# A change to a kernel

A Trainium2 kernel in raw Bass. Each change is traced through the code before it is run; then its result is given, and at the end why.

## The inputs

From the reference program:

~~~python
D_MODEL = 1024
BATCH = 1
SEQ = 256
DEPTH = 1
DEC_BATCH = 8
DEC_SEQ = 1
PAST_LEN = 2048
PAGE_SIZE = 128
N_META = 16
CONV_WIDTH = 31
D_CONV = D_MODEL
N_RET_HEADS = 4
RET_DK = D_MODEL // N_RET_HEADS
RET_DV = 2 * RET_DK
D_QK = N_RET_HEADS * RET_DK
D_V = N_RET_HEADS * RET_DV
CHUNK = 128
ROPE_BASE = 10000.0
N_GROUPS = 4
EXPERTS_PER_GROUP = 4
N_EXPERTS = N_GROUPS * EXPERTS_PER_GROUP
TOP_K_INNER = 2
D_EXPERT = D_MODEL // 2
EPS = 1e-6
D_IN = 2 * D_CONV + 2 * D_QK + 2 * D_V + 2 * D_MODEL
kernel_name = 'hybrid_conv_retention_hmoe_step'
_drawn_inputs = setup_inputs
def setup_inputs(seed: int = 0) -> dict:
    key = jax.random.key(seed)
    ks = jax.random.split(key, 32)
    def nrm(k, shape, scale):
        return jax.random.normal(k, shape, jnp.float32) * scale
    L = DEPTH
    return {
        'x_prompt': nrm(ks[0], (BATCH, SEQ, D_MODEL), 1.0),
        'x_sample': nrm(ks[1], (DEC_BATCH, DEC_SEQ, D_MODEL), 1.0),
        'state_ret': nrm(ks[2], (L, DEC_BATCH, N_RET_HEADS, RET_DK, RET_DV), 0.5),
        'state_conv': nrm(ks[3], (L, DEC_BATCH, CONV_WIDTH - 1, D_CONV), 0.5),
        'meta_tokens': nrm(ks[4], (N_META, D_MODEL), 1.0),
        'norm_mix_g': 1.0 + nrm(ks[5], (L, D_MODEL), 0.02),
        'w_in': nrm(ks[6], (L, D_MODEL, D_IN), D_MODEL ** -0.5),
        'b_gates': nrm(ks[7], (L, 2 * D_MODEL), 0.02),
        'conv_w': nrm(ks[8], (L, CONV_WIDTH, D_CONV), CONV_WIDTH ** -0.5),
        'conv_b': nrm(ks[9], (L, D_CONV), 0.02),
        'conv_ln_g': 1.0 + nrm(ks[10], (L, D_CONV), 0.02),
        'conv_ln_b': nrm(ks[11], (L, D_CONV), 0.02),
        'w_conv_out': nrm(ks[12], (L, D_CONV, D_MODEL), D_CONV ** -0.5),
        'ret_gn_g': 1.0 + nrm(ks[13], (L, D_V), 0.02),
        'w_ret_out': nrm(ks[14], (L, D_V, D_MODEL), D_V ** -0.5),
        'w_o': nrm(ks[15], (L, D_MODEL, D_MODEL), D_MODEL ** -0.5),
        'norm_ffn_g': 1.0 + nrm(ks[16], (L, D_MODEL), 0.02),
        'w_coarse': nrm(ks[17], (L, D_MODEL, N_GROUPS), D_MODEL ** -0.5),
        'b_coarse': nrm(ks[18], (L, N_GROUPS), 0.01),
        'w_fine': nrm(ks[19], (L, D_MODEL, N_EXPERTS), D_MODEL ** -0.5),
        'b_fine': nrm(ks[20], (L, N_EXPERTS), 0.01),
        'w_gate_e': nrm(ks[21], (L, N_EXPERTS, D_MODEL, D_EXPERT), D_MODEL ** -0.5),
        'w_up_e': nrm(ks[22], (L, N_EXPERTS, D_MODEL, D_EXPERT), D_MODEL ** -0.5),
        'w_down_e': nrm(ks[23], (L, N_EXPERTS, D_EXPERT, D_MODEL), D_EXPERT ** -0.5),
        'norm_final_g': 1.0 + nrm(ks[24], (D_MODEL,), 0.02),
    }
def setup_inputs(seed=0):
    import zlib
    import numpy as np
    out = dict(_drawn_inputs(seed))
    spreads = {}
    factors = {'b_gates': 8.0,
     'conv_ln_g': 19.187,
     'conv_ln_b': 18.75,
     'ret_gn_g': 21.54,
     'b_coarse': 22.365,
     'b_fine': 31.529,
     'norm_final_g': 7.822,
     'norm_ffn_g': 5.113}
    for name, (base, spread) in spreads.items():
        noise = np.random.default_rng([zlib.crc32(name.encode()), seed]).standard_normal(out[name].shape)
        drawn = base * np.exp(spread * noise) if base else spread * noise
        out[name] = __import__('jax').numpy.asarray(drawn.astype(out[name].dtype))
    for name, factor in factors.items():
        out[name] = (out[name] * factor).astype(out[name].dtype)
    return out
~~~

## The kernel

This version passes the check below. Parts that the changes do not touch are left out, as marked.

~~~python
import concourse.bass as bass
from concourse import mybir
from contextlib import ExitStack
import numpy as np
D = 1024
KT = D // 128
SEQ, NMETA, NSAMP = 256, 16, 8
TP = NMETA + SEQ
T = TP + NSAMP
TOKENS = [(0, 128), (128, 128), (256, T - 256)]
ARRIVAL = (0, 2, 1)
NH, DK, DV = 4, 256, 512
# ... lines 13 to 19 left out
GAMMA = [1.0 - 2.0 ** (-5 - h) for h in range(NH)]
CAP = 128
N = T - NMETA
MT = [(0, 128), (128, 128), (256, N - 256)]
# ... lines 24 to 26 left out
WS = 3
RS = 5
ES = 4
# ... lines 30 to 35 stand in the diff
                  ("norm_ffn", 8), ("norm_final", 8)):
    PAR[_name] = _n
    _n += _k
# ... lines 39 to 41 left out
for _name, _k in (("ident", 128), ("eps", 1), ("cos", T), ("sin", T), ("mask", NH * TP), ("kdecay", 3 * NH),
# ... lines 43 to 49 left out
def laid_out_vectors(inputs):
    A = {n: np.asarray(a) for n, a in inputs.items()}
# ... lines 52 to 63 left out
def laid_out_tokens(inputs):
    A = {n: np.asarray(inputs[n]) for n in ("meta_tokens", "x_prompt", "x_sample")}
# ... lines 66 to 97 left out
    for tt, (t0, n) in enumerate(TOKENS):
# ... lines 99 to 124 left out
FIRST = {}
# ... lines 126 to 128 left out
STEP0 = FIRST["v"] + 5
# ... lines 130 to 170 left out
def _tiles():
    add = TILES.append
    for f in range(KT):
        add((("xt", f), "D"))
    for w in range(NMIX):
        u = UNITS[w]
        s, i = u
        if s == "ret":
            if i % 2:
                add((("m", w), "A"))
        elif s in ("q", "k", "v", "glu_b"):
            add((("m", w), "A"))
        elif s in ("gate_b", "glu_a", "cout", "wo"):
            add((("m", w), "D"))
        elif s in ("gate_a", "gret"):
            add((("m", w), "A"))
        if FIRST["v"] < w <= FIRST["v"] + 16:
# ... lines 188 to 194 stand in the diff
                add((("score", k // 4), "D"))
                add((("kt", k // 4, 0), "A"))
                add((("kt", k // 4, 1), "K"))
            if k < 16 and k % 4 == 1:
                for et in range(4):
                    add((("o", k // 4, et), "A"))
# ... lines 201 to 203 left out
            if k >= 5 and (k - 5) % 4 == 0 and k <= 17:
                add((("ot", (k - 5) // 4), "A"))
            if k >= 6 and (k - 6) % 4 == 0 and k <= 18:
                add((("gm", (k - 6) // 4), "D"))
            if k >= 7 and (k - 7) % 4 == 0 and k <= 19:
                add((("gv", (k - 7) // 4), "A"))
            if k in (20, 21):
                add((("ut", k - 20), "A"))
        if w == FIRST["wo"] + 4:
            for tt in range(3):
                add((("xk", 0, tt), "D"))
            add((("lg", 0), "D"))
        if w == LN_MEAN:
            add((("lm",), "D"))
        if w == LN_VAR:
            add((("lv",), "A"))
# ... lines 220 to 228 stand in the diff
                add((("pt", i), "D"))
        for hf in range(2):
            add((("xp", 0, hf, r), "D"))
        for e in range(NE + 1):
            if e < NE:
                add((("hg", e, r), "A"))
# ... lines 235 to 252 left out
_cnt = {"A": 0, "D": 0, "K": 0, "L": 0, "F": 0}
for _i, (_name, _f) in enumerate(TILES):
    _cnt[_f] += 1
    TILE[_name] = (_i, _f, _cnt[_f])
for _w, _u in enumerate(UNITS):
    UNIT_TILE[_w] = TILE[("m", _w | 1 if _u[0] == "ret" else _w)][0]
SLOT, BEFORE, _last = {}, {}, {}
for _w in range(len(UNITS)):
    SLOT[_w] = _w % WS
# ... lines 262 to 268 stand in the diff
    with ctx:
        def sb(name, shape, dt=f32):
            return ctx.enter_context(nc.sbuf_tensor(name, shape, dt))
        def sem(name):
            return ctx.enter_context(nc.semaphore(name))
# ... lines 274 to 294 left out
        with ExitStack() as mx:
            def mo(sets):
# ... lines 297 to 304 left out
                mx.enter_context(nc.sbuf_tensor(f"hold_{s[0][0]}", [128, most // 4], f32))
# ... lines 306 to 324 left out
        with ExitStack() as me:
            def mt(name, shape, dt=f32):
                return me.enter_context(nc.sbuf_tensor(name, shape, dt))
# ... lines 328 to 332 left out
            hs = KT * T * 4 * 2
# ... lines 334 to 346 left out
            room([ring_hi[0], ring_lo[0], ring_hi[1], ring_lo[1], Q], hs * 2)
            raw += [mt(f"raw{i}", [128, 2048]) for i in range(WS, RS)]
            xk = mt("xk", [128, 3, D])
# ... lines 350 to 353 left out
            pt = mt("pt", [128, 2, N], f32r)
            wslot = mt("wslot", [128, 2, NE])
            pl = mt("pl", [128, 2, 3])
# ... lines 357 to 362 stand in the diff
            yy[tt] = raw[raw_slot(NCM + YY_CHUNKS[n])][:, :].rearrange("p (c d) -> p c d", c=2)
        ring_hi[2], ring_lo[2] = w_hi[:, 1:3, :].rearrange("p a n -> p (a n)"), w_lo[:, 1:3, :].rearrange("p a n -> p (a n)")
        g_b, gf_b = Y[:, 0, :], xg[:, 0, :]
        h_hi, h_lo = RH["h_hi"], RH["h_lo"]
        v_tok, k_tok, k_two, P, osb, v_two = [R1[f"v_{h}"] for h in range(NH)], R1["k_tok"], R1["k_two"], R1["P"], R1["osb"], R1["v_two"]
# ... lines 368 to 372 left out
        S_more = xT[:, :, :].rearrange("p k n -> p (k n)")[:, 0:4 * DV].rearrange("p (s a e) -> p s a e", s=2, a=2)
# ... lines 374 to 390 left out
        x_in = [sem(f"x_in{i}") for i in range(3)]
        ident_in, con_in, vec_in, sc_in, xT_in = (sem(n) for n in ("ident_in", "con_in", "vec_in", "sc_in", "xT_in"))
        ones_ready = sem("ones_ready")
        table_ready, std0_ready, xs_ready = sem("table_ready"), sem("std0_ready"), sem("xs_ready")
        raw_in = [sem(f"raw_in{i}") for i in range(RS)]
        S_in = [sem(f"S_in{i}") for i in range(SLOTS)]
        S_stored = [sem(f"S_stored{i}") for i in range(SLOTS)]
# ... lines 398 to 403 stand in the diff
        act_freed, dve_freed = sem("act_freed"), sem("dve_freed")
        act_chain, dve_chain = sem("act_chain"), sem("dve_chain")
        S_used, S_scaled = sem("S_used"), sem("S_scaled")
        sig_ready, sq_ready, h_ready, hhi_ready, hlo_ready = (sem(n) for n in ("sig_ready", "sq_ready", "h_ready", "hhi_ready", "hlo_ready"))
        qk_ready, qm_ready, oc_ready, osq_ready, std_ready = (sem(n) for n in ("qk_ready", "qm_ready", "oc_ready", "osq_ready", "std_ready"))
        y_ready, yhi_ready, ylo_ready = sem("y_ready"), sem("yhi_ready"), sem("ylo_ready")
        m_ready, mhi_ready, mlo_ready = sem("m_ready"), sem("mhi_ready"), sem("mlo_ready")
        cc_ready, csq_ready, cz_ready, chi_ready, clo_ready, csig_ready = (sem(n) for n in ("cc_ready", "csq_ready", "cz_ready", "chi_ready", "clo_ready", "csig_ready"))
        conv_step, osb_ready, rot_ready, x2_ready = sem("conv_step"), sem("osb_ready"), sem("rot_ready"), sem("x2_ready")
        ex_ready, d_ready, member_ready, pos_ready = (sem(n) for n in ("ex_ready", "d_ready", "member_ready", "pos_ready"))
        ssq_ready, std2_ready, wrg_ready, h2_ready, A_ready = (sem(n) for n in (
            "ssq_ready", "std2_ready", "wrg_ready", "h2_ready", "A_ready"))
        idx_ready, half_used, xhi_ready, aThi_ready = (sem(n) for n in ("idx_ready", "half_used", "xhi_ready", "aThi_ready"))
        chunk_hi, chunk_lo = sem("chunk_hi"), sem("chunk_lo")
        h2_out, mcon_in, g_in, zero_ready, count_ready = (sem(n) for n in ("h2_out", "mcon_in", "g_in", "zero_ready", "count_ready"))
        xg_in = [sem(f"xg_in{i}") for i in range(2)]
        y_out = [sem(f"y_out{i}") for i in range(2)]
        yy_in = [sem(f"yy_in{i}") for i in range(3)]
        gf_in, csum_ready, csamp_done, ga_ready, cdev_ready, khi_ready, klo_ready = sem("gf_in"), sem("csum_ready"), sem("csamp_done"), sem("ga_ready"), sem("cdev_ready"), sem("khi_ready"), sem("klo_ready")
        zeroed, vw_ready, q_ready, yhi_last, ylo_last, fin_ready, sum_done = (sem(n) for n in (
            "zeroed", "vw_ready", "q_ready", "yhi_last", "ylo_last", "fin_ready", "sum_done"))
        fin_t, fin_y, fin_ssq, fin_std, fin_h = (sem(n) for n in ("fin_t", "fin_y", "fin_ssq", "fin_std", "fin_h"))
# ... lines 426 to 431 left out
        def bank(name):
            return banks[TILE[name][0] % BANKS]
        def seen(e, name):
            e.wait_ge(tile_ready, TILE[name][0] + 1)
        def evacuated(e, name):
            _, f, k = TILE[name]
            if f == "F":
                e.wait_ge(fin_y, 3)
            else:
                e.wait_ge({"A": act_freed, "D": dve_freed, "K": klo_ready, "L": ylo_last}[f], k)
# ... lines 442 to 485 left out
        def _(sp):
            for tt in ARRIVAL:
                t0, nt = TOKENS[tt]
                sp.dma_start(x_tok[0:nt, tt, :], L["tokens"][t0:t0 + nt]).then_inc(x_in[tt], 16)
            def load_weights(c):
                before = RAW_BEFORE[c]
                if before is None and c >= NCM:
                    sp.wait_ge(clo_ready, KT)
                elif before is not None:
                    if before < NCM:
                        sp.wait_ge(lo_ready, 2 * before + 2)
                    else:
# ... lines 498 to 508 stand in the diff
                for i in range(2):
                    sp.wait_ge(y_out[i], scattered(rd + 1))
                for n, tt in enumerate((2, 0, 1)):
                    t0, nt = MT[tt]
                    sp.wait_ge(chunk_lo, NCE * rd + (YY_CHUNKS[n] + 1 if not rd else NCE))
                    sp.dma_start(yy[tt][0:nt, :, :], YD[2 * t0:2 * (t0 + nt), :].rearrange("(t c) d -> t c d", c=2)).then_inc(yy_in[tt], 16)
            rows_back(0)
            def more(r):
                sp.wait_ge(sum_done, 3 * r)
# ... lines 518 to 520 left out
            later_rounds(sp, fullest(sp), more)
            seen(sp, ("xp", NE - 1, 1, 0))
            sp.dma_start(gf_b, L["norm_final"]).then_inc(gf_in, 16)
            for n, tt in enumerate((2, 0, 1)):
                sp.wait_ge(fin_h, 2 * n + 2)
                if tt == 2:
                    sp.dma_start(O["y_sample"][:, 0, :], xk[0:8, 2, :]).then_inc(y_stored, 16)
                else:
                    sp.dma_start(O["y_prompt"][0, tt * 128:(tt + 1) * 128], xk[:, tt, :]).then_inc(y_stored, 16)
# ... lines 530 to 536 stand in the diff
            pool.dma_start(stT[:, :, :], L["state_conv_t"]).then_inc(sc_in, 16)
            seen(pool, ("m", 0))
            pool.dma_start(O["conv_sample"][0, :, 0:CW - 2, :], A["state_conv"][0, :, 1:CW - 1, :]).then_inc(rows_stored, 16)
            def load(n):
                h, b = n // 8, n % 8
                src = A["state_ret"][0, b, h].rearrange("(t p) e -> p t e", p=128)
                pool.dma_start(state(n)[:, :, :], src).then_inc(S_in[n % SLOTS], 16)
            def store(n):
                h, b = n // 8, n % 8
                dst = O["ret_sample"][0, b, h].rearrange("(t p) e -> p t e", p=128)
# ... lines 547 to 552 left out
                load(n)
            def store_prompt(h):
                for dt in range(2):
# ... lines 556 to 569 stand in the diff
            pool.dma_start(xT[:, :, :], L["tokens_t"]).then_inc(xT_in, 16)
            evacuated(pool, ("ut", 1))
            ut = utok[0:PAD + NSAMP, :, :].rearrange("p a b -> p (a b)")
            pool.dma_start(O["conv_prompt"][0, 0], ut[0:PAD, :]).then_inc(rows_stored, 16)
            pool.dma_start(O["conv_sample"][0, :, CW - 2, :], ut[PAD:PAD + NSAMP, :]).then_inc(rows_stored, 16)
            pool.wait_ge(rows_stored, 16 * 3)
            pool.wait_ge(clo_ready, KT)
            pool.dma_start(mcon[:, :], C2).then_inc(mcon_in, 16)
            pool.dma_start(g_b, L["norm_ffn"]).then_inc(g_in, 16)
            for i in range(2):
                pool.memset(xg[:, i, :], 0.0).then_inc(zero_ready, 1)
            def clear_rows(rd):
                pool.wait_ge(zero_ready, 2 * rd + 2)
                for i in range(0, 2 * N, CAP):
                    k = min(CAP, 2 * N - i)
                    pool.dma_start(YD[i:i + k, :], xg[0:k, (i // CAP) % 2, :]).then_inc(zeroed, 16)
# ... lines 586 to 615 left out
        def _(act):
# ... lines 617 to 621 left out
            def hi(w):
# ... lines 623 to 627 left out
                    unit_used(act, BEFORE[w])
                act.activation(part_view(w_hi, w), raw_view(w), ACT.Copy).then_inc(hi_ready, 1)
            def hi_chunk(k):
# ... lines 631 to 636 stand in the diff
                for tt, (t0, nt) in enumerate(MT):
                    seen(act, ("xk", half, tt))
                    n_sq = 3 * half + tt
# ... lines 640 to 643 left out
                    act.activation(Y[0:nt, 1, 512 * (n_sq % 2):512 * (n_sq % 2) + 512], bank(("xk", half, tt))[0:nt, :], ACT.Square,
                                   accum_out=ssq2[0:nt, tt, half:half + 1]).then_inc(ssq_ready, 1)
            def free(ins):
                ins.then_inc(act_freed, 1)
            def scaled(n):
                act.wait_ge(S_in[n % SLOTS], 16 * (n // SLOTS + 1))
                v = state(n)[:, :, :].rearrange("p t e -> p (t e)")
                act.activation(v, v, ACT.Copy, scale=GAMMA[n // 8]).then_inc(S_scaled, 1)
            act.dma_start(con[:, 0:FIRST_CON], C[:, 0:FIRST_CON]).then_inc(ident_in, 16)
            act.dma_start(vec[:, :], L["vectors"]).then_inc(vec_in, 16)
# ... lines 654 to 662 left out
            act.dma_start(con[:, FIRST_CON:NCON], C[:, FIRST_CON:NCON]).then_inc(con_in, 16)
# ... lines 664 to 670 left out
            act.activation(pick[:, :], ident[0:80, 96:104], ACT.Copy).then_inc(pick_ready, 1)
            act.wait_ge(pick_ready, 1)
            act.activation(pick[0:24, :], ident[0:24, 16:24], ACT.Copy).then_inc(pick_ready, 1)
            act.activation(pick[32:56, :], ident[32:56, 48:56], ACT.Copy).then_inc(pick_ready, 1)
            for w in range(NMIX):
                s, i = UNITS[w]
                if w == FIRST["wo"]:
                    act.wait_ge(m_ready, KT)
                    act.activation(m_hi[:, KT - 1, OUT], yb[:, KT - 1, OUT], ACT.Copy).then_inc(mhi_ready, 1)
# ... lines 680 to 684 left out
                        act.activation(ln_sq[:, 4 * hf:4 * hf + 4, OUT], conv[:, 4 * hf:4 * hf + 4, OUT], ACT.Square).then_inc(csq_ready, 1)
                for f in [f for f in range(ET) if ON_AT[f] == w]:
                    if f == 0:
# ... lines 688 to 694 stand in the diff
                    act.activation(on_hi[:, f, OUT], oT[:, f, OUT], ACT.Copy).then_inc(yhi_ready, 1)
                if w > FIRST["cout"] and w < FIRST["cout"] + 8:
                    f = w - 1 - FIRST["cout"]
                    act.wait_ge(m_ready, f + 1)
                    act.activation(m_hi[:, f, OUT], yb[:, f, OUT], ACT.Copy).then_inc(mhi_ready, 1)
# ... lines 700 to 740 left out
                if w == FIRST["q"]:
                    act.wait_ge(con_in, 16)
                if FIRST["v"] < w <= FIRST["v"] + 16:
                    j = w - 1 - FIRST["v"]
                    seen(act, ("vt", j))
                    b = bank(("vt", j))
                    act.activation(v_tok[j // 4][:, 0:2, j % 4 * 128:(j % 4 + 1) * 128], b[:, 0:256].rearrange("p (t n) -> p t n", t=2), ACT.Copy)
                    free(act.activation(v_tok[j // 4][0:24, 2, j % 4 * 128:(j % 4 + 1) * 128], b[0:24, 256:384], ACT.Copy))
                if STEP0 <= w < STEP0 + STEPS:
                    k = w - STEP0
                    if k == 0:
# ... lines 752 to 758 stand in the diff
                            if h >= 1:
                                act.wait_ge(Sp_stored[dt], 16 * h)
# ... lines 761 to 766 stand in the diff
                                                 scale=kdecay[:, tt, h:h + 1])
                        free(ins)
                        seen(act, ("kt", h, 1))
                        for q in (32, 0):
                            act.activation(k_two[q:q + 16, :], bank(("kt", h, 1))[0:16, 0:DK], ACT.Copy,
# ... lines 772 to 775 left out
                        for q in (32, 0):
                            act.activation(P_two[q:q + 16, :], P[0:16, 416:432], ACT.Copy).then_inc(phi_ready, 1)
# ... lines 778 to 801 left out
                    if k >= 7 and (k - 7) % 4 == 0 and k <= 19:
# ... lines 803 to 805 left out
                            act.wait_ge(std_ready, h)
                        free(act.activation(rstd[:, OUT], bank(("gv", h))[:, OUT], ACT.Sqrt, bias=eps))
# ... lines 808 to 815 stand in the diff
                    h = (w - STEP0 + 1) // 4
                    evacuated(act, ("vt", 4 * h + 3))
                    if h == 0:
                        act.wait_ge(two_clear, 2)
                    if h >= 2:
                        seen(act, ("vb", 4 * h - 5, 1))
                        act.wait_ge(vlo_ready, h - 1)
                        seen(act, ("S", h - 2, 1))
                    act.activation(v_two[0:24, h % 2, :], v_tok[h][0:24, 2, :], ACT.Copy).then_inc(vhi_ready, 1)
                    act.activation(v_two[64:80, h % 2, :], v_tok[h][0:16, 2, :], ACT.Copy).then_inc(vhi_ready, 1)
                if STEP0 - 1 <= w < STEP0 + 15:
# ... lines 827 to 839 left out
                if LN_OUT < w <= LN_OUT + 4:
                    for f in range(2 * (w - LN_OUT - 1), 2 * (w - LN_OUT)):
                        act.wait_ge(csig_ready, f + 1)
                        act.activation(c_hi[:, f, OUT], ln_sq[:, f, OUT], ACT.Copy).then_inc(chi_ready, 1)
# ... lines 844 to 846 left out
                if w == FIRST["wo"] + 5:
# ... lines 848 to 851 left out
            act.activation(count_r[:, :], mcon[:, 0:256], ACT.Copy).then_inc(count_ready, 1)
            act.activation(warm[:, 1:2], eps[0:1, :], ACT.Sqrt)
            squares(1)
            act.wait_ge(std2_ready, 1)
            act.activation(rs2[:, :], rs2[:, :], ACT.Sqrt, scale=1.0 / D, bias=eps).then_inc(std2_ready, 1)
# ... lines 857 to 868 stand in the diff
                    act.activation(x_hi[:, e % 2, 4 * hf:4 * hf + 4, :],
                                   bank(("xp", e, hf, rd))[:, :].rearrange("p (k c) -> p k c", k=4), ACT.Copy).then_inc(xhi_ready, 1)
            def experts_act(rd):
# ... lines 872 to 880 left out
                for e in range(NE + 1):
# ... lines 882 to 891 left out
                    if e > 0:
# ... lines 893 to 895 left out
                        act.activation(aT_hi[:, :, :], bank(("tr", e - 1, rd))[:, :].rearrange("p (k c) -> p k c", k=4),
                                       ACT.Copy).then_inc(aThi_ready, 1)
# ... lines 898 to 922 left out
            for n, tt in enumerate((2, 0, 1)):
                nt = MT[tt][1]
                act.wait_ge(fin_y, n + 1)
                act.activation(yy[tt][0:nt, 0, :], xk[0:nt, tt, :], ACT.Square, accum_out=ssq2[0:nt, tt, 0:1]).then_inc(fin_ssq, 1)
# ... lines 927 to 930 left out
        def _(dve):
# ... lines 932 to 936 left out
            def free(ins):
                ins.then_inc(dve_freed, 1)
# ... lines 939 to 950 left out
                    free(dve.tensor_copy(xk[0:nt, tt, half * 512:(half + 1) * 512], bank(("xk", half, tt))[0:nt, :]))
            def gained(half, tt):
# ... lines 953 to 956 left out
                dve.tensor_tensor(h2[0:nt, tt, sl], src, g_b[0:nt, sl], ALU.mult).then_inc(h2_ready, 1)
# ... lines 958 to 1010 left out
            for w in range(NMIX):
                s, i = UNITS[w]
                if w == FIRST["wo"]:
                    dve.wait_ge(mhi_ready, KT)
                    dve.tensor_tensor(m_lo[:, KT - 1, OUT], yb[:, KT - 1, OUT], m_hi[:, KT - 1, OUT].bitcast(f32), ALU.subtract).then_inc(mlo_ready, 1)
# ... lines 1016 to 1021 stand in the diff
                    dve.wait_ge(mhi_ready, f + 1)
                    dve.tensor_tensor(m_lo[:, f, OUT], yb[:, f, OUT], m_hi[:, f, OUT].bitcast(f32), ALU.subtract).then_inc(mlo_ready, 1)
# ... lines 1024 to 1089 left out
                if w == FIRST["v"]:
                    dve.wait_ge(rot_ready, 8)
                    dve.memset(osb[:, :], 0.0)
                    dve.memset(k_two[:, :].bitcast(f32), 0.0).then_inc(two_clear, 1)
                    dve.memset(v_two[:, :, :].bitcast(f32), 0.0).then_inc(two_clear, 1)
# ... lines 1095 to 1099 left out
                if STEP0 <= w < STEP0 + STEPS:
                    k = w - STEP0
                    if k < 16 and k % 4 == 0:
                        h = k // 4
                        dve.wait_ge(vhi_ready, 2 * h + 1)
                        dve.tensor_tensor(v_two[32:56, h % 2, :], v_tok[h][0:24, 2, :], v_two[0:24, h % 2, :].bitcast(f32),
                                          ALU.subtract).then_inc(vlo_ready, 1)
# ... lines 1107 to 1126 left out
                    if k < 16 and k % 4 == 0:
                        h = k // 4
                        dve.wait_ge(khi_ready, 2 * h + 2)
                        dve.scalar_tensor_tensor(out=k_two[64:80, :], in0=bank(("kt", h, 1))[0:16, 0:DK], scalar=kdecay[0:16, 2, h:h + 1],
                                                 in1=k_two[0:16, :].bitcast(f32), op0=ALU.mult, op1=ALU.subtract).then_inc(klo_ready, 1)
# ... lines 1132 to 1310 left out
                free(dve.tensor_copy(pt[:, i, :], bank(("pt", i))[:, 0:N]))
# ... lines 1312 to 1369 left out
            def row_sum(rd, tt, part):
# ... lines 1371 to 1374 left out
                else:
                    dve.tensor_tensor(xk[0:nt, tt, :], xk[0:nt, tt, :], yy[tt][0:nt, 0, :], ALU.add).then_inc(sum_done, 1)
# ... lines 1377 to 1416 left out
        def _(pe):
            at = {"i": 0}
            def opened(name):
                i = TILE[name][0]
                assert i == at["i"], (name, TILES[at["i"]])
                at["i"] += 1
                if i >= BANKS:
                    evacuated(pe, TILES[i - BANKS][0])
                return banks[i % BANKS]
            def done(ins):
                ins.then_inc(tile_ready, 1)
# ... lines 1428 to 1447 left out
            for f in range(KT):
                b = opened(("xt", f))
                for n_tt, tt in enumerate(ARRIVAL):
                    t0, nt = TOKENS[tt]
# ... lines 1452 to 1457 left out
            def turn_over(n):
                for i in range(n):
                    pe.matmul(o_samp[:, :], ident, con[:, 0:512], start=i == 0, stop=i == n - 1)
# ... lines 1461 to 1489 left out
            for w in range(NMIX):
# ... lines 1491 to 1504 left out
                else:
# ... lines 1506 to 1515 left out
                    else:
                        done(passes(b[:, 0:T], w, 8, xh, xl))
                if w == FIRST["wo"] + 4:
                    evacuated(pe, ("m", w - 2))
                    to_tokens(0)
                if FIRST["v"] < w <= FIRST["v"] + 16:
                    j = w - 1 - FIRST["v"]
                    evacuated(pe, ("m", w - 1))
                    b = opened(("vt", j))
                    for tt, (t0, nt) in enumerate(TOKENS):
                        ins = pe.transpose(b[0:nt, tt * 128:tt * 128 + 128], vT[:, j % 2, t0:t0 + nt], ident)
# ... lines 1527 to 1533 stand in the diff
                        pe.wait_ge(vhi_ready, 2 * h + 2)
                        pe.wait_ge(vlo_ready, h + 1)
                        for dt in range(2):
                            b = opened(("S", h, dt))
                            for tt in range(2):
                                pe.matmul(b[:, :], k_tok[:, tt, dt * 128:(dt + 1) * 128], v_tok[h][:, tt, :], start=tt == 0, stop=False)
                            done(pe.matmul(b[:, :], k_two[:, dt * 128:(dt + 1) * 128], v_two[:, h % 2, :], start=False, stop=True))
                    if k < 16 and k % 4 == 0:
                        h = k // 4
                        pe.wait_ge(rot_ready, 8)
                        b = opened(("score", h))
# ... lines 1545 to 1562 left out
                    if k < 16 and k % 4 == 1:
# ... lines 1564 to 1566 left out
                        pe.wait_ge(vhi_ready, 2 * h + 2)
                        pe.wait_ge(vlo_ready, h + 1)
# ... lines 1569 to 1584 left out
                    if k < 16:
                        h = k // 4
                        for j in range(2):
                            smp = 2 * (k % 4) + j
                            b = opened(("vb", k, j))
                            pe.wait_ge(vhi_ready, 2 * h + 2)
                            pe.wait_ge(vlo_ready, h + 1)
# ... lines 1592 to 1614 left out
                    if k in (20, 21):
                        q = k - 20
                        evacuated(pe, ("m", FIRST["q"] - 1))
                        b = opened(("ut", q))
                        for f in range(4):
                            ins = pe.transpose(b[0:PAD + NSAMP, f * 128:(f + 1) * 128], u[:, 4 * q + f, TP:UW], ident)
                        done(ins)
                if w == LN_MEAN:
                    pe.wait_ge(csum_ready, 1)
                    b = opened(("lm",))
                    done(pe.matmul(b[:, OUT], cst("mean_d"), ln_sq[:, 0, OUT], start=True, stop=True))
                if w == LN_VAR:
                    pe.wait_ge(csum_ready, 2)
# ... lines 1628 to 1635 stand in the diff
            before, ones = count_r[:, 0:128], count_r[:, 128:256]
            for tt, (_, nt) in enumerate(MT):
                for k in range(tt + 1):
                    nk = MT[k][1]
                    lhs = before if k == tt else ones
                    pe.matmul(b[0:nt, tt * NE:(tt + 1) * NE], lhs[0:nk, 0:nt], member[0:nk, k, :], start=k == 0, stop=k == tt)
# ... lines 1642 to 1648 stand in the diff
                for c in range(2):
                    for tt, (_, nt) in enumerate(MT):
                        ins = pe.matmul(b[:, 0:2 * NE], A_[0:nt, c, tt, :], V_[0:nt, c, tt, :, :].rearrange("p v e -> p (v e)"),
                                        start=c == 0 and tt == 0, stop=c == 1 and tt == 2)
                done(ins)
            def weigh(rd):
                pe.wait_ge(vw_ready, 1)
                b = opened(("ws", rd))
                for c in range(2):
                    for tt, (_, nt) in enumerate(MT):
# ... lines 1659 to 1668 left out
            def last_part(i, tt, j):
                t0, nt = MT[tt]
# ... lines 1671 to 1675 left out
            def to_features(e, rd):
                pe.wait_ge(xg_in[e % 2], 16 * ((rd * NE + e) // 2 + 1))
                for hf in range(2):
# ... lines 1679 to 1682 left out
                    done(ins)
            def stream(out, chunk, rd, xh, xl, first, last):
# ... lines 1685 to 1687 left out
                for kk in range(4):
                    for j, (a, b) in enumerate(((xh, hi), (xl, hi), (xh, lo))):
                        ins = pe.matmul(out, a[:, kk, :], b[:, kk, :], start=first and kk == 0 and j == 0,
                                        stop=last and kk == 3 and j == 2)
                return ins
# ... lines 1693 to 1699 stand in the diff
                    turn_over(1)
                to_features(0, rd)
                if not rd:
                    turn_over(1)
                for e in range(NE + 1):
                    if e < NE:
                        evacuated(pe, ("xp", e, 1, rd))
                        b = opened(("hg", e, rd))
# ... lines 1708 to 1757 left out
def kernel(**inputs):
# ... lines 1759 to 1763 left out
    arrays, A, O = {}, {}, {}
    w = laid_out_weights({n: _np.asarray(inputs[n]) for n in _WEIGHTS})
    arrays["weights"] = w
    W = nc.dram_tensor("weights", w.shape, _mybir.dt.from_np(w.dtype), kind="ExternalInput").ap()
    for name in _INS:
        a = _np.ascontiguousarray(inputs[name])
        arrays[f"in_{name}"] = a
        A[name] = nc.dram_tensor(f"in_{name}", a.shape, _mybir.dt.from_np(a.dtype), kind="ExternalInput").ap()
    tokens = laid_out_tokens(inputs)
    state = _np.asarray(inputs["state_conv"])[0].reshape(NSAMP * PAD, D)
    L = {}
    for name, a in (("tokens", tokens), ("tokens_t", by_feature(tokens[NMETA:])), ("state_conv_t", by_feature(state)),
# ... lines 1776 to 1779 left out
        L[name] = nc.dram_tensor(name, a.shape, _mybir.dt.from_np(a.dtype), kind="ExternalInput").ap()
    c = constants()
    arrays["constants"] = c
    C = nc.dram_tensor("constants", c.shape, _mybir.dt.from_np(c.dtype), kind="ExternalInput").ap()
    for name, shape in _OUTS:
        O[name] = nc.dram_tensor(f"out_{name}", shape, _mybir.dt.float32, kind="ExternalOutput").ap()
    c2 = moe_constants()
    arrays["moe_constants"] = c2
# ... lines 1788 to 1793 stand in the diff
~~~

## The check

Each version is built for the chip and then run in the instruction-level simulator with its race detector on. The run must end, and the outputs must be finite and agree with the reference within bounds. A version can fail by a data race, a semaphore race, a deadlock, NaN or inf, wrong values, a read of memory that it has not written, or a refusal by the build. The simulator fills memory that was never written with NaN and refuses most reads of bytes that still belong to an earlier tile.

## Change 1, to the kernel above

~~~diff
--- before.py
+++ after.py
@@ -30,6 +30,7 @@
 LOOK = 3
 ABSENT = 2048
 LAST = (NE - 2, NE - 1)
+LATE = (2, 3)
 PAR = {}
 _n = 0
 for _name, _k in (("norm_mix", 8), ("b_gates", 16), ("conv_b", 8), ("ln_g", 8), ("ln_b", 8), ("gn_g", 16),
@@ -188,7 +189,7 @@
             add((("vt", w - 1 - FIRST["v"]), "A"))
         if STEP0 <= w < STEP0 + STEPS:
             k = w - STEP0
-            if 4 <= k <= 16 and k % 4 == 0:
+            if 4 <= k <= 16 and k % 4 == 0 and k // 4 - 1 not in LATE:
                 for dt in range(2):
                     add((("S", k // 4 - 1, dt), "A"))
             if k < 16 and k % 4 == 0:
@@ -220,9 +221,14 @@
     for tt in range(3):
         add((("xk", 1, tt), "A"))
     add((("lg", 1), "D"))
+    for dt in range(2):
+        add((("S", LATE[0], dt), "A"))
     add((("pos",), "D"))
+    add((("S", LATE[1], 0), "A"))
     for r in range(ROUNDS):
         add((("idx", r), "D"))
+        if r == 0:
+            add((("S", LATE[1], 1), "A"))
         add((("ws", r), "D"))
         if r == 0:
             for i in range(2):
@@ -262,7 +268,7 @@
     if SLOT[_w] in _last:
         BEFORE[_w] = _last[SLOT[_w]]
     _last[SLOT[_w]] = _w
-def build(nc, A, W, L, H2, YD, C, C2, O):
+def build(nc, A, W, L, H2, YD, LATER, C, C2, O):
     f32, f32r = mybir.dt.float32, mybir.dt.float32r
     ALU, ACT, AX = mybir.AluOpType, mybir.ActivationFunctionType, mybir.AxisListType
     ctx = ExitStack()
@@ -357,6 +363,13 @@
             count_r = mt("count_r", [128, 256], f32r)
         with ExitStack() as me:
             h2 = me.enter_context(nc.sbuf_tensor("h2", [128, 3, D], f32))
+        with ExitStack() as me:
+            me.enter_context(nc.sbuf_tensor("over_late", [128, 2 * hs // 4], f32))
+            v_late = me.enter_context(nc.sbuf_tensor("v_late", [128, 2, 2, DV], f32))
+            k_late = me.enter_context(nc.sbuf_tensor("k_late", [128, 2, 2, DK], f32))
+            v_late_two = me.enter_context(nc.sbuf_tensor("v_late_two", [80, 2, DV], f32r))
+        k_late_two = pt[0:80, :, :].rearrange("p a n -> p (a n)")[:, 0:2 * DK].rearrange("p (a d) -> p a d", a=2)
+        V_SP, K_SP, V2_SP, K2_SP = LATER
         YY_CHUNKS = (NCE - 5, NCE - 4, NCE - 3)
         yy = [None] * 3
         for n, tt in enumerate((2, 0, 1)):
@@ -398,6 +411,7 @@
         pick_ready, two_clear, vhi_ready, vlo_ready = sem("pick_ready"), sem("two_clear"), sem("vhi_ready"), sem("vlo_ready")
         phi_ready, plo_ready = sem("phi_ready"), sem("plo_ready")
         Sp_stored = [sem(f"Sp_stored{i}") for i in range(2)]
+        late_k, late_v, late_in, late_stored = sem("late_k"), sem("late_v"), [sem(f"late_in{i}") for i in range(2)], sem("late_stored")
         rows_stored, y_stored = sem("rows_stored"), sem("y_stored")
         hi_ready, lo_ready = sem("hi_ready"), sem("lo_ready")
         tile_ready = sem("tile_ready")
@@ -498,11 +512,46 @@
                         sp.wait_ge(chunk_lo, before - NCM + 1)
                 src = W[c if c < NCM else NCM + (c - NCM) % NCE]
                 sp.dma_start(raw[raw_slot(c)][:, :], src).then_inc(raw_in[raw_slot(c)], 16)
+            def keys_out(i):
+                h = LATE[i]
+                evacuated(sp, ("kt", h, 0))
+                evacuated(sp, ("kt", h, 1))
+                sp.dma_start(K_SP[i], k_tok[:, :, :]).then_inc(late_v if i else late_k, 16)
+                sp.dma_start(K2_SP[i], k_two[:, :].bitcast(f32)).then_inc(late_v if i else late_k, 16)
+            def values_out(i):
+                h = LATE[i]
+                evacuated(sp, ("vt", 4 * h + 3))
+                sp.dma_start(V_SP[i], v_tok[h][:, 0:2, :]).then_inc(late_v, 16)
+                sp.wait_ge(vhi_ready, 2 * h + 2)
+                sp.wait_ge(vlo_ready, h + 1)
+                sp.dma_start(V2_SP[i], v_two[:, h % 2, :].bitcast(f32)).then_inc(late_v, 16)
+            def late_back():
+                seen(sp, ("m", FIRST["gate_b"] - 1))
+                sp.wait_ge(rows_stored, 16 * 3)
+                sp.wait_ge(late_k, 16 * 2)
+                sp.wait_ge(late_v, 16 * 6)
+                for i in range(2):
+                    sp.dma_start(v_late[:, i], V_SP[i]).then_inc(late_in[i], 16)
+                    sp.dma_start(k_late[:, i], K_SP[i]).then_inc(late_in[i], 16)
+                    sp.dma_start(v_late_two[:, i, :].bitcast(f32), V2_SP[i]).then_inc(late_in[i], 16)
+                    sp.dma_start(k_late_two[:, i, :].bitcast(f32), K2_SP[i]).then_inc(late_in[i], 16)
             for c in range(NCM + RS + 2):
+                if c == (STEP0 + 10 + 7) // 2:
+                    keys_out(0)
+                    values_out(0)
+                if c == (STEP0 + 14 + 7) // 2:
+                    values_out(1)
+                    keys_out(1)
+                if c == (FIRST["gate_b"] + 4 + 7) // 2:
+                    late_back()
                 load_weights(c)
             for tt, (t0, nt) in enumerate(MT):
                 sp.wait_ge(h2_ready, 4 + tt)
                 sp.dma_start(H2[t0:t0 + nt, :], h2[0:nt, tt, :]).then_inc(h2_out, 16)
+            for i, h in enumerate(LATE):
+                for dt in range(2):
+                    evacuated(sp, ("S", h, dt))
+                    sp.dma_start(O["ret_prompt"][0, 0, h, dt * 128:(dt + 1) * 128, :], v_late[:, i, dt, :]).then_inc(late_stored, 16)
             for c in range(NCM + RS + 2, NCM + NCE):
                 load_weights(c)
             def rows_back(rd):
@@ -530,7 +579,8 @@
             sp.wait_ge(y_stored, 16 * 3)
             all_stored(sp)
             for i in range(2):
-                sp.wait_ge(Sp_stored[i], 16 * NH)
+                sp.wait_ge(Sp_stored[i], 16 * (NH - 2))
+            sp.wait_ge(late_stored, 16 * 4)
         @block.gpsimd
         def _(pool):
             pool.wait_ge(x_in[1], 16)
@@ -556,14 +606,13 @@
                     evacuated(pool, ("S", h, dt))
                     pool.dma_start(O["ret_prompt"][0, 0, h, dt * 128:(dt + 1) * 128, :], S_out[:, dt, :]).then_inc(Sp_stored[dt], 16)
             for n in range(32):
-                if n % 8 == 2 and n >= 10:
+                if n % 8 == 2 and n >= 10 and n // 8 - 1 not in LATE:
                     store_prompt(n // 8 - 1)
                 store(n)
                 if n >= 1 and n - 1 + SLOTS < 32:
                     pool.wait_ge(S_stored[(n - 1) % SLOTS], 16 * ((n - 1) // SLOTS + 1))
                     pool.wait_ge(S_used, n)
                     load(n - 1 + SLOTS)
-            store_prompt(NH - 1)
             for i in (5, 6):
                 pool.wait_ge(S_stored[i], 16 * len(range(i, 32, SLOTS)))
             pool.wait_ge(S_used, 32)
@@ -631,6 +680,8 @@
                 c = NCM + k
                 act.wait_ge(raw_in[raw_slot(c)], 16 * RAW_COUNT[c])
                 ring_free(act, k)
+                if k == 3:
+                    act.wait_ge(late_stored, 16 * 4)
                 act.activation(ring_view(ring_hi, k), raw[raw_slot(c)][:, :].rearrange("p (k n) -> p k n", k=4),
                                ACT.Copy).then_inc(chunk_hi, 1)
             def squares(half):
@@ -688,7 +739,7 @@
                         seen(act, ("o", NH - 1, 3))
                         act.wait_ge(vlo_ready, NH)
                     if f == 7:
-                        seen(act, ("S", NH - 1, 1))
+                        act.wait_ge(late_v, 16 * 6)
                     if f == 8:
                         seen(act, ("ot", NH - 1))
                     act.wait_ge(y_ready, f + 1)
@@ -752,7 +803,7 @@
                         act.wait_ge(qm_ready, 1)
                     if k < 16:
                         scaled(2 * k + 1)
-                    if 4 <= k <= 16 and k % 4 == 0:
+                    if 4 <= k <= 16 and k % 4 == 0 and k // 4 - 1 not in LATE:
                         h = k // 4 - 1
                         for dt in range(2):
                             seen(act, ("S", h, dt))
@@ -761,6 +812,8 @@
                             free(act.activation(S_out[:, dt, :], bank(("S", h, dt))[:, :], ACT.Copy))
                     if k < 16 and k % 4 == 0:
                         h = k // 4
+                        if h == LATE[1]:
+                            act.wait_ge(late_k, 16 * 2)
                         for tt in range(2):
                             seen(act, ("kt", h, 0))
                             ins = act.activation(k_tok[:, tt, :], bank(("kt", h, 0))[:, tt * DK:tt * DK + DK], ACT.Copy,
@@ -808,8 +861,8 @@
                     if k in (20, 21):
                         q = k - 20
                         if q == 0:
-                            act.wait_ge(Sp_stored[0], 16 * NH)
-                            act.wait_ge(Sp_stored[1], 16 * NH)
+                            act.wait_ge(Sp_stored[0], 16 * (NH - 2))
+                            act.wait_ge(Sp_stored[1], 16 * (NH - 2))
                         seen(act, ("ut", q))
                         free(act.activation(utok[0:PAD + NSAMP, q, :], bank(("ut", q))[0:PAD + NSAMP, :], ACT.Copy))
                 if STEP0 - 1 <= w < STEP0 + 15 and (w - STEP0 + 1) % 4 == 0:
@@ -857,12 +910,23 @@
             act.activation(warm[:, 3:4], eps[0:1, :], ACT.Exp)
             act.wait_ge(ex_ready, 1)
             act.activation(rt[:, :, 0:4], rt[:, :, 0:4], ACT.Exp).then_inc(ex_ready, 1)
+            def rest_of(tt):
+                nt = MT[tt][1]
+                act.wait_ge(h2_ready, 4 + tt)
+                free(act.activation(xk[0:nt, tt, 512:1024], bank(("xk", 1, tt))[0:nt, :], ACT.Copy))
+            def late_state(i):
+                h = LATE[i]
+                seen(act, ("S", h, 1))
+                for dt in range(2):
+                    free(act.activation(v_late[:, i, dt, :], bank(("S", h, dt))[:, :], ACT.Copy))
+            rest_of(0)
+            rest_of(1)
             act.wait_ge(d_ready, 1)
             act.activation(rt[:, :, 8:9], rt[:, :, 8:9], ACT.Exp).then_inc(d_ready, 1)
             act.activation(warm[:, 4:5], eps[0:1, :], ACT.Silu)
-            for tt, (t0, nt) in enumerate(MT):
-                act.wait_ge(h2_ready, 4 + tt)
-                free(act.activation(xk[0:nt, tt, 512:1024], bank(("xk", 1, tt))[0:nt, :], ACT.Copy))
+            rest_of(2)
+            for i in range(2):
+                late_state(i)
             def x_parts(e, rd):
                 for hf in range(2):
                     seen(act, ("xp", e, hf, rd))
@@ -1016,6 +1080,8 @@
                 lo(w + 2)
                 for f in [f for f in range(ET) if ON_AT[f] == w]:
                     dve.wait_ge(yhi_ready, f + 1)
+                    if f == 5:
+                        dve.wait_ge(late_v, 16 * 6)
                     dve.tensor_tensor(on_lo[:, f, OUT], oT[:, f, OUT], on_hi[:, f, OUT].bitcast(f32), ALU.subtract).then_inc(ylo_ready, 1)
                 if w > FIRST["cout"] and w < FIRST["cout"] + 8:
                     f = w - 1 - FIRST["cout"]
@@ -1527,7 +1593,7 @@
                     done(ins)
                 if STEP0 <= w < STEP0 + STEPS:
                     k = w - STEP0
-                    if 4 <= k <= 16 and k % 4 == 0:
+                    if 4 <= k <= 16 and k % 4 == 0 and k // 4 - 1 not in LATE:
                         h = k // 4 - 1
                         evacuated(pe, ("kt", h, 0))
                         evacuated(pe, ("kt", h, 1))
@@ -1628,8 +1694,16 @@
                     b = opened(("lv",))
                     done(pe.matmul(b[:, OUT], cst("mean_d"), ln_sq[:, 0, OUT], start=True, stop=True))
             evacuated(pe, ("m", NMIX - 2))
+            def late_state(i, dt):
+                if dt == 0:
+                    pe.wait_ge(late_in[i], 16 * 4)
+                b = opened(("S", LATE[i], dt))
+                for tt in range(2):
+                    pe.matmul(b[:, :], k_late[:, i, tt, dt * 128:(dt + 1) * 128], v_late[:, i, tt, :], start=tt == 0, stop=False)
+                done(pe.matmul(b[:, :], k_late_two[:, i, dt * 128:(dt + 1) * 128], v_late_two[:, i, :], start=False, stop=True))
             to_tokens(1)
-            turn_over(4)
+            late_state(0, 0)
+            late_state(0, 1)
             pe.wait_ge(member_ready, 1)
             pe.wait_ge(count_ready, 1)
             b = opened(("pos",))
@@ -1642,7 +1716,7 @@
             for k, (_, nk) in enumerate(MT):
                 ins = pe.matmul(b[:, 3 * NE:4 * NE], ones[0:nk, :], member[0:nk, k, :], start=k == 0, stop=k == 2)
             done(ins)
-            turn_over(4)
+            late_state(1, 0)
             def find(rd):
                 pe.wait_ge(A_ready, rd + 1)
                 b = opened(("idx", rd))
@@ -1693,7 +1767,7 @@
             def experts_pe(rd):
                 find(rd)
                 if not rd:
-                    turn_over(2)
+                    late_state(1, 1)
                 weigh(rd)
                 if not rd:
                     last_places()
@@ -1788,6 +1862,8 @@
     C2 = nc.dram_tensor("moe_constants", c2.shape, _mybir.dt.from_np(c2.dtype), kind="ExternalInput").ap()
     H2 = nc.dram_tensor("h2_rows", (N, D), _mybir.dt.float32).ap()
     YD = nc.dram_tensor("y_rows", (2 * N, D), _mybir.dt.float32).ap()
-    build(nc, A, W, L, H2, YD, C, C2, O)
+    LATER = (nc.dram_tensor("v_later", (2, 128, 2, DV), _mybir.dt.float32).ap(), nc.dram_tensor("k_later", (2, 128, 2, DK), _mybir.dt.float32).ap(),
+             nc.dram_tensor("v_two_later", (2, 80, DV), _mybir.dt.float32).ap(), nc.dram_tensor("k_two_later", (2, 80, DK), _mybir.dt.float32).ap())
+    build(nc, A, W, L, H2, YD, LATER, C, C2, O)
     r = _run(nc, [arrays], core_ids=[0])
     return tuple(r.results[0][f"out_{name}"] for name, _ in _OUTS)
~~~

### Trace

1. Hunks in order.
- `LATE = (2, 3)`: heads 2 and 3 lose their in-loop S tiles.
- TILES: four "A" tiles are added after `("lg", 1)`, around `pos` and `idx`.
- `v_late`, `k_late`, `v_late_two` lie at 2*hs bytes; `k_late_two` is a view of `pt`; four DRAM scratch tensors are added.
- Semaphores `late_k`, `late_v`, `late_in[2]`, `late_stored`.
- SP: `keys_out`, `values_out`, `late_back`, four state stores, final waits.
- Pool: `store_prompt` for heads 0 and 1 only.
- ACT: wait at `hi_chunk(3)`, `late_v` at f==7, `late_k` before head 3's keys, new `Sp_stored` counts, `rest_of` split, `late_state`.
- DVE: `late_v` at f==5.
- PE: late matmuls replace `turn_over`.

2. Tile order. `opened` asserts the TILES order. Call `("xk",1,0)` index n. The list gives xk n..n+2, lg n+3, S(2,0) n+4, S(2,1) n+5, pos n+6, S(3,0) n+7, idx n+8, S(3,1) n+9, ws n+10. PE issues `to_tokens(1)`, `late_state(0,0)`, `(0,1)`, pos, `late_state(1,0)`, `find(0)`, `late_state(1,1)`, `weigh(0)`. The names meet in the same order. The `r == 0` guard matches `if not rd`.

3. ACT's free count. "A" tiles after the mix are xk 0, 1, 2, then S(2,0), S(2,1), S(3,0), S(3,1). ACT frees through `rest_of(0)`, `rest_of(1)`, `rest_of(2)`, then two for i=0 and two for i=1. Seven frees stand in tile order, so every `evacuated` value names the right bank.

4. Can PE and ACT wait on each other? BANKS is not printed; one of eight banks holds `o_samp`, so take seven. S(3,0) needs xk(1,0) freed, idx needs xk(1,1), S(3,1) needs xk(1,2). ws needs lg, pt0 needs S(2,0), pt1 needs S(2,1). ACT frees S(3,0) only after `seen(act, ("S", 3, 1))`; PE reopens that bank at n+14, after it has completed n+9. No loop there.

5. `rest_of(0)` and `rest_of(1)` now stand before `act.wait_ge(d_ready, 1)` and wait for `h2_ready` 4 and 5. If DVE made those only after ACT's `d_ready` increment, this would hang. DVE's order at that place is left out. The split, with only tile 2 left behind the wait, fits a DVE order where the first two come earlier, but no printed line closes it.

6. SP pacing. `keys_out(0)` stands before load c=(STEP0+17)//2. Chunks below it reach unit STEP0+15 or later, and kt(2) is evacuated at k=8. ACT waits for `late_k` 32 at k=12. SP's preceding load waits for `lo_ready` of a chunk three slots back, around unit STEP0+9. SP gets there. `values_out(1)` needs vt(15), at w=STEP0+11, and `vlo_ready` 4 at k=12; its chunk starts near STEP0+20. No cycle.

7. Counts. `late_k` gets K_SP[0] and K2_SP[0], 32. `late_v` gets V0, V2_0, V1, V2_1, K1, K2_1: six, and every wait asks 96. `late_in[i]` gets four, wait 64. `late_stored` gets four, wait 64. Each is a full total, so the DMA warning in the Trainium skill, "Why a DMA increments its semaphore by 16", about partial counts does not bite.

8. Are the sources complete when copied? `k_two` rows 0:16 and 32:48 come from ACT, 64:80 from DVE; the DVE op waits `khi_ready` 2h+2, and SP waits `klo_ready` h+1 by `evacuated(("kt",h,1))`. Gaps were set by memset. `v_two` is covered by `vhi_ready` 2h+2 and `vlo_ready` h+1. Values of `v_tok[h]` wait for vt(4h+3). Head 3 overwrites `k_tok` and `k_two` only after `late_k` 32. Head 3's `v_two` takes slot 1, head 2's slot 0.

9. Who overwrites sources later? `on_hi` at f<7 has no `late_v` wait; formerly f==7 guarded the S(3) operands. Does f<7 lie over `v_tok[2]`? The R1 layout is left out. DVE's guard at f==5 differs from ACT's at f==7, as separate layouts would give. Not closed by a printed line.

10. Prompt stores. `store_prompt` runs at n=10 and 18, heads 0 and 1; ACT at h=1 waits `Sp_stored` 16. `utok` and the end wait 32 = 16*(NH-2). Consistent, no stale 64 remains.

11. Late buffers. `v_late` is 8192 bytes at 35840 from the base, then 4096 and 4096. SP's loop to NCM+RS+2 loads all five raw slots, and chunks 5 and 6 need `chunk_lo` 1 and 2, before H2 is stored. If `raw[3]` began at 35840, its load would destroy `v_late`. The allocations before `room(..., hs * 2)` are left out. `h2` is 12288 bytes at the base while chunks 0 and 1 are converted, so the rings likely start behind another section and raw lies further. The guard at chunk 3 suggests that the overlap is with something first written then. The overlap cannot be settled here.

12. Does `hi_chunk(3)` precede ACT's `late_state`? Its callers are left out. SP's loads force only chunks 0 and 1 before the H2 stores, and LOOK is 3. SP's state stores need only ACT's frees and no chunk above 2, so a call inside the expert loop cannot hang.

13. `k_late_two` takes 512 of 528 words of `pt`, rows 0:80. DVE writes `pt` after `pt` tiles, which PE produces after S(3,1). Matmul operands keep the old dtypes provided `k_tok` and `v_tok` are float32, as the DMAs imply. An f32r tile filled by DMA through a float32 view is new; the passing memset through the same kind of view is accepted, and the stored bits are already rounded. The Trainium skill does not say whether the build objects.

14. In-place reuse: ACT writes `v_late[:, i]` after `seen(("S", h, 1))`, and PE matmuls complete in order, so both reads of `v_late[:, i]` are over. SP stores after `evacuated`.

15. `late_back` waits for `("m", gate_b-1)` and all three row stores, so `utok` is finished. Other tenants of that region are not printed.

16. Weighing. Every protocol that is printed closes: tile order, frees, DMA totals, prompt counts. The open places are memory overlaps (steps 9, 11, 15), giving a race if wrong, and the `h2_ready` order. The riskiest new access is the reload into `v_late` and ACT's overwrite of it; `seen(act, ("S", h, 1))` and `late_stored` close its printed part. The guards at uneven indices look fitted to the real layout. The forecast leans to a pass, with a data race as the main alternative.

Verdict before the run: it passes the check (chance of passing: 60 in 100).

### Result

The version passed the check. It also gave the right result on a Trainium2 chip.

## Why change 1 passed

A near version failed with a data race:

~~~text
PsumBankConflict: PSUM bank conflict (core 0): PE WRITE(bank4) and the earlier Activation READ(bank4) both use PSUM bank 4, partitions 0-31, and nothing orders them: the earlier instruction is Activation instruction #424 and engine PE is only synchronized with Activation instructions through #420.
Prior Instruction I-2392 : ACT Activation wait:S[h2_ready]>=6 out=[dt.float32@xk_set+2560:[[3072, 8], [1, 512]]] in=[dt.float32@bank4_set:[[512, 8], [1, 512]], 0, 1, 0] func=ActivationFunctionType.Copy  update:S[act_freed]++1
[cut]
~~~

From that version to this one:

~~~diff
--- before.py
+++ after.py
@@ -922,10 +922,10 @@
             rest_of(0)
             rest_of(1)
-            late_state(0)
             act.wait_ge(d_ready, 1)
             act.activation(rt[:, :, 8:9], rt[:, :, 8:9], ACT.Exp).then_inc(d_ready, 1)
             act.activation(warm[:, 4:5], eps[0:1, :], ACT.Silu)
             rest_of(2)
-            late_state(1)
+            for i in range(2):
+                late_state(i)
             def x_parts(e, rd):
                 for hf in range(2):
~~~

The delicate place is the single counter `act_freed`. `evacuated` waits for the ordinal of a tile among the "A" tiles, so the wait names the right bank only if ACT frees in TILES order. That order is `("xk", 1, 0)`, `1`, `2`, then S(2,0), S(2,1), S(3,0), S(3,1). Here `rest_of(2)` stands before `for i in range(2):` / `late_state(i)`, so the third free of this group is the copy out of xk(1,2).

The near version called `late_state(0)` before `rest_of(2)`. Its third free was then the S(2,0) copy, and PE took it for xk(1,2). The message fits: I-2392 waits `h2_ready`>=6, reads 8 partitions of bank4 and adds to `act_freed`, which is `rest_of(2)`. Counting back from #424 over Silu, Exp and the two state copies, #420 is likely the S(2,0) copy. PE knew ACT only through that one.

PE's write is not named. With seven banks in rotation it would be S(3,1), `late_state(1, 1)`; BANKS is not printed, so this is likely only.

The rule of the count comes from the code; that nothing ordered the pair comes from the message. The Trainium skill on PSUM says that a TensorE write and a ScalarE read in one bank and quadrant raise a collision error on the chip. The near version on a chip: not run.

The trace in hindsight. The forecast was right. Step 3 decided it: it recounted the seven frees in tile order, which is exactly what the near version broke. Recounted and holding: the tile order of step 2, 96 for `late_v`, 64 for `late_in` and `late_stored`, 32 for `Sp_stored`, 35840 bytes from the base, 512 of 528 words of `pt`. Step 4 guessed seven banks. Steps 5, 9, 11, 12 and 15 rested on left-out lines. The pass settles that the `h2_ready` order does not hang, that no harmful overlap showed in the run, and that the build accepts the f32r tiles filled through float32 views. Step 16 named the `v_late` overwrite as riskiest and ranked the free order nowhere.

To carry over. When evacuations of new PSUM tiles are slotted among old ones and all of them increment one shared counter, list the consumer's increments in program order against the tile list, and check that each ordinal waited for belongs to the tile whose bank is reopened.
